# A change to a kernel

A Trainium2 kernel in Tile. Each change is traced through the code before it is run; then its result is given, and at the end why.

## The inputs

From the reference program:

~~~python
D_MODEL = 1024
BATCH = 1
SEQ = 1024
DEPTH = 2
DEC_BATCH = 8
DEC_SEQ = 4
PAST_LEN = 2048
PAGE_SIZE = 128
HEAD_DIM = 64
N_Q_HEADS = 8
N_KV_HEADS = 2
Q_PER_KV = N_Q_HEADS // N_KV_HEADS
ATTN_WIDTH = N_Q_HEADS * HEAD_DIM
KV_WIDTH = N_KV_HEADS * HEAD_DIM
WINDOW = 128
ROPE_THETA = 10000.0
ATTN_SCALE = HEAD_DIM ** -0.5
SSM_HEAD_DIM = 64
N_SSM_HEADS = 16
SSM_WIDTH = N_SSM_HEADS * SSM_HEAD_DIM
N_SSM_GROUPS = 2
HEADS_PER_GROUP = N_SSM_HEADS // N_SSM_GROUPS
D_STATE = 128
CONV_W = 4
CONV_DIM = SSM_WIDTH + 2 * N_SSM_GROUPS * D_STATE
SSD_CHUNK = 128
MIX_WIDTH = ATTN_WIDTH + SSM_WIDTH
SPLITS = [ATTN_WIDTH,
          ATTN_WIDTH + KV_WIDTH,
          ATTN_WIDTH + 2 * KV_WIDTH,
          ATTN_WIDTH + 2 * KV_WIDTH + SSM_WIDTH,
          ATTN_WIDTH + 2 * KV_WIDTH + SSM_WIDTH + CONV_DIM]
IN_PROJ_WIDTH = ATTN_WIDTH + 2 * KV_WIDTH + SSM_WIDTH + CONV_DIM + N_SSM_HEADS
D_FF = -(-8 * D_MODEL // (3 * 256)) * 256
EPS = 1e-6
def setup_inputs(seed: int = 0) -> dict:
    key = jax.random.key(seed)
    ks = jax.random.split(key, 24)
    f32 = jnp.float32
    def nrm(k, shape, scale):
        return jax.random.normal(k, shape, f32) * scale
    n_win = min(WINDOW, PAST_LEN)
    dt0 = jnp.exp(jax.random.uniform(ks[10], (DEPTH, N_SSM_HEADS), f32)
                  * (math.log(0.1) - math.log(0.001)) + math.log(0.001))
    return {
        'x_prompt': nrm(ks[0], (BATCH, SEQ, D_MODEL), 1.0),
        'x_sample': nrm(ks[1], (DEC_BATCH, DEC_SEQ, D_MODEL), 1.0),
        'cache_win_k': nrm(ks[2], (DEPTH, DEC_BATCH, n_win, N_KV_HEADS, HEAD_DIM), 1.0),
        'cache_win_v': nrm(ks[3], (DEPTH, DEC_BATCH, n_win, N_KV_HEADS, HEAD_DIM), 1.0),
        'state_conv': nrm(ks[4], (DEPTH, DEC_BATCH, CONV_W - 1, CONV_DIM), 1.0),
        'state_ssm': nrm(ks[5], (DEPTH, DEC_BATCH, N_SSM_HEADS, SSM_HEAD_DIM, D_STATE), 0.5),
        'norm_mix': 1.0 + nrm(ks[6], (DEPTH, D_MODEL), 0.02),
        'w_in': nrm(ks[7], (DEPTH, D_MODEL, IN_PROJ_WIDTH), D_MODEL ** -0.5),
        'q_norm': 1.0 + nrm(ks[8], (DEPTH, HEAD_DIM), 0.02),
        'k_norm': 1.0 + nrm(ks[9], (DEPTH, HEAD_DIM), 0.02),
        'sinks': nrm(ks[11], (DEPTH, N_Q_HEADS), 0.5),
        'conv_w': nrm(ks[12], (DEPTH, CONV_W, CONV_DIM), CONV_W ** -0.5),
        'conv_b': nrm(ks[13], (DEPTH, CONV_DIM), 0.01),
        'dt_bias': dt0 + jnp.log(-jnp.expm1(-dt0)),
        'a_log': jnp.log(jax.random.uniform(ks[14], (DEPTH, N_SSM_HEADS), f32, 1.0, 16.0)),
        'd_skip': 1.0 + nrm(ks[15], (DEPTH, N_SSM_HEADS), 0.1),
        'ssm_norm': 1.0 + nrm(ks[16], (DEPTH, SSM_WIDTH), 0.02),
        'w_out': nrm(ks[17], (DEPTH, MIX_WIDTH, D_MODEL), MIX_WIDTH ** -0.5),
        'norm_ffn': 1.0 + nrm(ks[18], (DEPTH, D_MODEL), 0.02),
        'w_gate_up': nrm(ks[19], (DEPTH, D_MODEL, 2 * D_FF), D_MODEL ** -0.5),
        'w_down': nrm(ks[20], (DEPTH, D_FF, D_MODEL), D_FF ** -0.5),
    }
def setup_inputs(seed=0):
    import zlib
    import numpy as np
    out = dict(_drawn_inputs(seed))
    spreads = {}
    factors = {'q_norm': 21.354, 'sinks': 42.914, 'conv_b': 2.899, 'ssm_norm': 2.88, 'norm_ffn': 3.295}
    for name, (base, spread) in spreads.items():
        noise = np.random.default_rng([zlib.crc32(name.encode()), seed]).standard_normal(out[name].shape)
        drawn = base * np.exp(spread * noise) if base else spread * noise
        out[name] = __import__('jax').numpy.asarray(drawn.astype(out[name].dtype))
    for name, factor in factors.items():
        out[name] = (out[name] * factor).astype(out[name].dtype)
    return out
~~~

## The kernel

This version passes the check below. Parts that the changes do not touch are left out, as marked.

~~~python
from collections import deque
from contextlib import ExitStack
import numpy as np
import concourse.bass as bass
import concourse.tile as tile
from concourse import mybir
from concourse._compat import with_exitstack
F32 = mybir.dt.float32
F32R = mybir.dt.float32r
I32 = mybir.dt.int32
AF = mybir.ActivationFunctionType
ALU = mybir.AluOpType
AX = mybir.AxisListType
P = 128
L = 2
D = 1024
S = 1024
NB = 8
NS = 32
T = S + NS
TW = 352
NT = 3
# ... lines 23 to 29 left out
IN_ORDER = "d x10 x8 x0 x1 x2 x3 z0 x11 z1 x9 x4 z2 x5 z3 x6 z4 x7 z5 v z6 z7 k q0 q1 q2 q3".split()
# ... lines 31 to 35 left out
def _shape_constants():
    c = {}
    k = np.arange(P)
    c["ident"] = np.eye(P)
# ... lines 40 to 61 left out
    pos = np.concatenate([np.arange(S), np.tile(PAST + np.arange(4), NB)]).astype(np.float32)
# ... lines 63 to 68 left out
class Flow:
# ... lines 70 to 73 left out
    def push(self, name, gen, after=0, needs=()):
        self.open.add(name)
        self.queue.append([name, gen, self.now + after, needs])
    def later(self, f, after=1):
        self.soon.append([after, f])
    def push_slow(self, name, gen, pace=2):
        self.pace = pace
        self.open.add(name)
# ... lines 82 to 102 left out
    def tick(self, n=1):
# ... lines 104 to 114 left out
        if self.slow and self.anchor:
            with self.tc.issue_after(self.anchor.ins):
# ... lines 117 to 124 left out
def tsl(t):
    return slice(t * TW, (t + 1) * TW)
def psl(t):
    return slice(t * TW, min((t + 1) * TW, S))
@with_exitstack
def body(ctx: ExitStack, tc, A, outs):
    nc = tc.nc
    (y_p, y_s, o_wkp, o_wvp, o_convp, o_ssmp, o_wks, o_wvs, o_convs, o_ssms) = outs
    V, SC, G, TE, SY = nc.vector, nc.scalar, nc.gpsimd, nc.tensor, nc.sync
    sb = ctx.enter_context(tc.tile_pool(name="sb", bufs=1))
    ps = ctx.enter_context(tc.tile_pool(name="ps", bufs=1, space=bass.MemoryType.PSUM))
    dr = ctx.enter_context(tc.tile_pool(name="dr", bufs=1, space=bass.MemoryType.DRAM))
    count = [0]
    def mk(tag, shape, dtype=F32, bufs=1):
        count[0] += 1
        return sb.tile(shape, dtype, tag=tag, name=f"{tag}_{count[0]}", bufs=bufs)
    def slot(tag, shape, dtype=F32):
        return mk(tag, shape, dtype, 2 if tag[0] == "F" else 1)
# ... lines 143 to 147 left out
    def pbank():
        return bank("p", 5)
# ... lines 150 to 152 left out
    SY.dma_start(out=cst[:, 0:P], in_=A["const"][:, 0:P])
    gmr = slot("F1", [16, P])
    SC.dma_start(out=gmr, in_=A["norm_mix"].rearrange("l (k p) -> (l k) p", p=P))
# ... lines 156 to 158 left out
    ident, tri, blk, ones = C("ident"), C("tri"), C("blk"), C("ones")
    x = bigs()
    xr = []
    def load_x(b):
        r = slot(("A0", "A1", "A2", "A3", "A4", "A5", "F3", "F3", "F2")[b], [P, D])
        if b < 8:
            SY.dma_start(out=r, in_=A["x_prompt"][0, b * P:(b + 1) * P, :])
        else:
            SY.dma_start(out=r[0:NS], in_=A["x_sample"].rearrange("b t d -> (b t) d"))
        xr.append(r)
    for b in range(3):
        load_x(b)
    s9 = sb.tile([P, 9], F32, name="s9")
    V.memset(s9, 0.0)
    SC.activation(s9, s9, AF.Square)
    vc = sb.tile([P, 176], F32, name="vc")
    pt = pbank()
    TE.transpose(pt[:, 0:16], gmr, ident[0:16, 0:16])
# ... lines 177 to 188 left out
    def split(hi, lo, src, eng=None):
        SC.copy(hi, src)
        if eng is None:
            flip[0] += 1
            eng = V if flip[0] % 2 else G
        eng.tensor_tensor(lo, src, hi.bitcast(F32), op=ALU.subtract)
    wlist, wready, load = deque(), {}, [None]
    def load_next():
# ... lines 197 to 199 left out
        if cw == 16:
            both = mk("whi", [P, nk, 32], F32R, bufs=3)
            SC.copy(both[:, :, 0:16], raw)
            G.tensor_tensor(both[:, :, 16:32], raw, both[:, :, 0:16].bitcast(F32), op=ALU.subtract)
            wready[k] = both, None
            return
        hi = mk("whi", [P, nk, cw], F32R, bufs=3)
        lo = mk("w", [P, nk, cw], F32R, bufs=WB)
        SC.copy(hi, raw)
        G.tensor_tensor(lo, raw, hi.bitcast(F32), op=ALU.subtract)
        wready[k] = hi, lo
# ... lines 211 to 214 left out
    def w_cols(w, l, r0, nk, c0, cw):
        src = w[l, r0:r0 + nk * P, c0:c0 + cw].rearrange("(k p) m -> p k m", p=P)
        return lambda raw: SY.dma_start(out=raw, in_=src)
    def mm3(out, w, c0, cw, xs, nk, start=True, stop=True):
        hi, lo = w
        c = slice(c0, c0 + cw)
        if lo is None:
            for k in range(nk):
                for low in ((0, 1) if k < nk - 1 else (1, 0)):
                    n = 16 if low else 32
                    TE.matmul(out[0:n], lhsT=hi[:, k, 0:n], rhs=xs(k)[low], start=(k == 0 and not low), stop=(k == nk - 1 and not low))
            return
        for k in range(nk):
            xh, xl = xs(k)
            TE.matmul(out, lhsT=hi[:, k, c], rhs=xh, start=(start and k == 0), stop=False)
            TE.matmul(out, lhsT=hi[:, k, c], rhs=xl, start=False, stop=False)
            TE.matmul(out, lhsT=lo[:, k, c], rhs=xh, start=False, stop=(stop and k == nk - 1))
    def act_tiles():
        return ([mk("ahi", [P, KD, TW], F32R, 3) for _ in range(NT)],
                [mk("alo", [P, KD, TW], F32R, 3) for _ in range(NT)])
    def rsqrt(tag, src, n, bufs=2, scale=1.0, room=None):
        p, w = src.shape
        v, y, a = (room[0:p, i] for i in range(3)) if room is not None else (mk(tag + c, [P, w], bufs=bufs)[0:p] for c in "vya")
        V.tensor_scalar(v, src, 1.0 / n, EPS, op0=ALU.mult, op1=ALU.add)
        V.tensor_scalar(y.bitcast(I32), v.bitcast(I32), 1, None, op0=ALU.arith_shift_right)
        V.tensor_scalar(y.bitcast(I32), y.bitcast(I32), -1, 0x5f3759df, op0=ALU.mult, op1=ALU.add)
        for i in range(3):
            V.tensor_tensor(a, y, y, op=ALU.mult)
            V.scalar_tensor_tensor(a, a, -0.5, v, op0=ALU.mult, op1=ALU.mult)
            V.scalar_tensor_tensor(y, a, 1.5, y, op0=ALU.add, op1=ALU.mult)
        if scale != 1.0:
            V.tensor_scalar(y, y, scale, None, op0=ALU.mult)
        return y
    def rstd_of(sq, n):
        w = sq.shape[-1]
        q = w // 4
        pt = pbank()
        for c in range(4):
            TE.matmul(pt[0:q, 16 * c:16 * c + 1], lhsT=sq[:, c * q:(c + 1) * q], rhs=ones[:, 0:1], start=True, stop=True)
        return rsqrt("r4", pt[0:q, 0:64:16], n)
    def on_all(y):
        q = y.shape[0]
        pt = pbank()
        for c in range(4):
            TE.transpose(pt[:, c * q:(c + 1) * q], y[:, c:c + 1].to_broadcast([q, P]), ident[0:q, 0:q])
        return pt[:, 0:4 * q]
    def on_heads(y):
        q = TW // 4
        pt = pbank()
        for a in range(2):
            ye = mk("R", [q, 4, 64], bufs=3)
            V.tensor_copy(ye, y[:, 4 * a:4 * a + 4].unsqueeze(2).to_broadcast([q, 4, 64]))
            for c in range(2):
                TE.transpose(pt[:, (2 * a + c) * q:(2 * a + c + 1) * q], ye[:, 2 * c:2 * c + 2, :].rearrange("p h d -> p (h d)"), ident[0:q, 0:q])
        return pt[:, 0:TW]
    def norm_sq(k, src, acc):
        if k == 0:
            SC.activation(acc, src, AF.Square)
        else:
            sq = mk("nsq", [P, TW], bufs=2)
            SC.activation(sq, src, AF.Square)
            V.tensor_tensor(acc, acc, sq, op=ALU.add)
    def norm_end(x, gcol, u, t, root):
        r = on_all(root)
        for k in range(KD):
            s = mk("nu", [P, TW], bufs=3)
            V.scalar_tensor_tensor(s, x[k][:, tsl(t)], gcol(k), r, op0=ALU.mult, op1=ALU.mult)
            split(u[0][t][:, k, :], u[1][t][:, k, :], s, G if k % 4 else V)
    def accs():
        return [mk("R", [P, 380], bufs=3)[:, 0:TW] for _ in range(NT)]
# ... lines 285 to 288 left out
    def accumulate(x, name, nk, xs, norm=None, after=None):
        def one(m, t, w, c0):
            pt = gbank()
            mm3(pt[:, 0:TW], w, c0, P, xs(t), nk)
            d = x[m][:, tsl(t)]
            flow.anchor = V.tensor_tensor(d, pt[:, 0:TW], d, op=ALU.add)
# ... lines 295 to 298 left out
        for m in range(4 if late else 8):
            w = weights(name + (m,))
            for t in range(NT):
# ... lines 302 to 304 left out
        if late:
            ws = [weights(name + (m,)) for m in (4, 6)]
            for t in range(NT):
                for m in range(4, 8):
                    one(m, t, ws[m // 2 - 2], m % 2 * P)
                if norm:
                    gcol, u, acc = norm
                    def root(t=t):
                        y = rstd_of(acc[t], D)
                        flow.later(lambda: norm_end(x, gcol, u, t, y))
                    flow.later(root)
                else:
                    after(t)
    def spill(x, dst):
# ... lines 319 to 325 stand in the diff
            return w_cols(A["w_in"], l, 0, KD, c0, cw), KD, cw
        def q_cols(i, l=l):
            win = A["w_in"][l].rearrange("(k p) m -> p k m", p=P)
            def fill(raw):
                for g in range(2):
                    c0 = Q0 + g * 256 + i * 64
                    d = SY.dma_start(out=raw[:, :, g * 64:g * 64 + 64], in_=win[:, :, c0:c0 + 64])
                return d
            return fill, KD, P
        def attn_rows(m, n, l=l):
# ... lines 336 to 354 left out
        for ib, nf in enumerate(FBLOCKS):
            for f in range(f0, f0 + nf):
                for part in range(2):
                    wlist.append(((l, "gu", part, f), (w_cols(A["w_gate_up"], l, 0, KD, part * FF + f * P, P), KD, P)))
            for m, n in (LATE if ib == len(FBLOCKS) - 1 else [(m, 1) for m in range(8)]):
                wlist.append(((l, "down", ib, m), (w_cols(A["w_down"], l, f0 * P, nf, m * P, n * P), nf, n * P)))
            f0 += nf
    for _ in range(2):
        load_next()
    for b in range(3, 9):
# ... lines 365 to 405 stand in the diff
    SY.dma_start(out=vrow[0:16], in_=A["norm_ffn"].rearrange("l (k p) -> (l k) p", p=P))
    SY.dma_start(out=vrow[16:32], in_=A["ssm_norm"].rearrange("l (k p) -> (l k) p", p=P))
    SY.dma_start(out=vrow[32:56], in_=A["conv_b"].rearrange("l (k p) -> (l k) p", p=P))
    for hh in range(2):
        SY.dma_start(out=vrow[56:58, hh * 64:hh * 64 + 64], in_=A["q_norm"])
        SY.dma_start(out=vrow[58:60, hh * 64:hh * 64 + 64], in_=A["k_norm"])
    SY.dma_start(out=wrow[0:96], in_=A["conv_w"].rearrange("l w (m p) -> (l w m) p", p=P))
    pt = pbank()
    TE.transpose(pt[:, 0:60], vrow[0:60], ident[0:60, 0:60])
    TE.transpose(pt[:, 80:176], wrow[0:96], ident[0:96, 0:96])
# ... lines 416 to 420 left out
    V.tensor_tensor(twice, ident[0:32, 0:16], ident[0:32, 16:32], op=ALU.add)
    with nc.allow_non_contiguous_dma(reason="a few small vectors"):
        SY.dma_start(out=h16[0:16, 0:2], in_=A["dt_bias"].rearrange("l h -> h l"))
        SY.dma_start(out=h16[0:16, 2:4], in_=A["a_log"].rearrange("l h -> h l"))
        SY.dma_start(out=h16[0:16, 4:6], in_=A["d_skip"].rearrange("l h -> h l"))
        SY.dma_start(out=h16[0:8, 6:8], in_=A["sinks"].rearrange("l h -> h l"))
    bc16 = sb.tile([P, 48], F32, name="bc16")
    SY.dma_start(out=bc16[:, 0:32], in_=A["a_log"].rearrange("l h -> (l h)").partition_broadcast(P))
    SY.dma_start(out=bc16[:, 32:48], in_=A["sinks"].rearrange("l h -> (l h)").partition_broadcast(P))
    SC.activation(h16[:, 2:4], h16[:, 2:4], AF.Exp)
    V.tensor_scalar(h16[:, 2:4], h16[:, 2:4], -1.0, None, op0=ALU.mult)
    SC.activation(bc16[:, 0:32], bc16[:, 0:32], AF.Exp)
    V.tensor_scalar(bc16, bc16, -1.0, None, op0=ALU.mult)
    def sel(j, dtype=F32):
        t = mk("sel", [16, 2, 64], dtype, bufs=2)
        G.tensor_copy(t, ident[0:16, 2 * j:2 * j + 2].unsqueeze(2).to_broadcast([16, 2, 64]))
        return t.rearrange("p h d -> p (h d)")
    dcol = sb.tile([P, 8, 2], F32, name="dcol")
    skc = sb.tile([P, 2, 2], F32, name="skc")
    pt = pbank()
    selk = slot("F2", [8, 2, 8, 4, 4])
    for g in range(2):
        V.tensor_copy(selk[:, g].rearrange("p a i t -> p a (i t)"),
                      ident[0:8, 4 * g:4 * g + 4].unsqueeze(2).to_broadcast([8, 4, 4]).unsqueeze(1).to_broadcast([8, 8, 4, 4]))
# ... lines 445 to 448 left out
    V.tensor_copy(dcol, pt[:, 0:16].rearrange("p (j l) -> p j l", j=8))
    V.tensor_scalar(skc, pt[:, 16:20].rearrange("p (j l) -> p j l", j=2), -1.0, None, op0=ALU.mult)
    spill(x, xd[0])
    for l in range(L):
        def proj(*parts):
            ws = [weights((l, p[0])) for p in parts]
            for t in range(NT):
                for w, p in zip(ws, parts):
                    pt = gbank()
                    mm3(pt[0:max(p[1], 32), 0:TW], w, 0, p[1], halves(u)(t), KD)
                    p[2](t, pt)
                    flow.tick()
        dtT = slot("A4", [32, T])
        W = P + NS
        dt, acum, wdec, endx = mk("dt", [P, W]), mk("acum", [P, P]), mk("wdec", [P, P]), mk("endx", [P, P])
        srh, srl = mk("sr", [16, 96 + P], F32R), mk("qs", [16, 96 + P], F32R)
        def steps():
            t1, t2 = (mk("nsq", [P, 2, TW // 2], bufs=2) for _ in range(2))
            zx, s1, s2, s3 = (t[:, i, 0:W] for t in (t1, t2) for i in range(2))
            V.memset(zx[:, P:W], 0.0)
            pt = pbank()
            for c in range(8):
                TE.matmul(pt[:, c * 16:(c + 1) * 16], lhsT=dtT[:, c * P:(c + 1) * P], rhs=twice, start=True, stop=True)
            TE.matmul(pt[0:16, P:W], lhsT=twice, rhs=dtT[:, S:T], start=True, stop=True)
            V.tensor_copy(zx[:, 0:P].rearrange("p (h c) -> p h c", h=16), pt[:, 0:P].rearrange("p (c h) -> p h c", h=16))
            V.tensor_copy(zx[0:16, P:W], pt[0:16, P:W])
            V.scalar_tensor_tensor(s1, zx, -1.0, zx, op0=ALU.mult, op1=ALU.min)
            SC.activation(s1, s1, AF.Exp)
            V.tensor_scalar(s2, s1, 2.0, None, op0=ALU.add)
            V.reciprocal(s2, s2)
            V.tensor_tensor(s1, s1, s2, op=ALU.mult)
            V.tensor_tensor(s2, s1, s1, op=ALU.mult)
            V.tensor_scalar(s3, s2, 1.0 / 17.0, None, op0=ALU.mult)
            for n in (15, 13, 11, 9, 7, 5, 3):
                V.scalar_tensor_tensor(s3, s3, 1.0 / n, s2, op0=ALU.add, op1=ALU.mult)
            V.scalar_tensor_tensor(s3, s3, 1.0, s1, op0=ALU.add, op1=ALU.mult)
            V.tensor_scalar(s1, zx, 0.0, None, op0=ALU.max)
            V.scalar_tensor_tensor(dt, s3, 2.0, s1, op0=ALU.mult, op1=ALU.add)
            dtA = s1[:, 0:P]
            V.tensor_tensor(dtA.rearrange("p (h c) -> p h c", h=16), dt[:, 0:P].rearrange("p (h c) -> p h c", h=16),
                            bc16[:, l * 16:l * 16 + 16].unsqueeze(2).to_broadcast([P, 16, 8]), op=ALU.mult)
            yield 3
            pt = pbank()
            TE.matmul(pt[:, 0:P], lhsT=tri, rhs=dtA, start=True, stop=True)
            TE.matmul(pt[:, P:2 * P], lhsT=ones, rhs=dtA, start=True, stop=True)
            V.tensor_copy(acum, pt[:, 0:P])
            V.tensor_tensor(wdec, pt[:, P:2 * P], acum, op=ALU.subtract)
            SC.activation(wdec, wdec, AF.Exp)
            V.tensor_tensor(wdec, wdec, dt[:, 0:P], op=ALU.mult)
            SC.activation(endx, pt[:, P:2 * P], AF.Exp)
# ... lines 499 to 507 stand in the diff
            for t in range(1, 4):
                V.tensor_tensor(sac[:, :, t:t + 1], sac[:, :, t:t + 1], sac[:, :, t - 1:t], op=ALU.add)
            sr = mk("nsq", [16, 96 + P], bufs=2)
            V.tensor_copy(sr[:, 0:32], dts)
            V.tensor_tensor(sr[:, 32:64].rearrange("p (b t) -> p b t", t=4), sac[:, :, 3:4].to_broadcast([16, NB, 4]), sac, op=ALU.subtract)
            SC.activation(sr[:, 32:64], sr[:, 32:64], AF.Exp)
            V.tensor_tensor(sr[:, 32:64], sr[:, 32:64], dts, op=ALU.mult)
            SC.activation(sr[:, 64:96], sac.rearrange("p b t -> p (b t)"), AF.Exp)
            s4 = sr[:, 96:96 + P].rearrange("p (b q s) -> p b q s", b=NB, q=4)
            for q in range(4):
                V.tensor_tensor(s4[:, :, q, :], sac[:, :, q:q + 1].to_broadcast([16, NB, 4]), sac, op=ALU.subtract)
            V.tensor_scalar(sr[:, 96:], sr[:, 96:], 0.0, None, op0=ALU.min)
            SC.activation(sr[:, 96:], sr[:, 96:], AF.Exp)
            V.tensor_tensor(sr[:, 96:], sr[:, 96:], C("m4")[0:16], op=ALU.mult)
            split(srh, srl, sr, V)
            yield
        cstT = mk("cstT", [P, 12, 24])
        pt = pbank()
        for i in range(2):
            csr = slot("F1", [24, 768])
            SY.dma_start(out=csr, in_=A["state_conv"][l, :, :, i * 768:i * 768 + 768].rearrange("b t c -> (b t) c"))
            for m in range(6):
                TE.transpose(pt[:, (i * 6 + m) * 24:(i * 6 + m + 1) * 24], csr[:, m * P:(m + 1) * P], ident[0:24, 0:24])
        V.tensor_copy(cstT.rearrange("p m c -> p (m c)"), pt[:, 0:288])
        rc = mk("rc", [P, 12, 27])
        def conv(m, dst):
            prev = [None]
            def evac(t, pt):
                n = min(TW, S - t * TW)
                R = mk("R", [P, 380], bufs=3)
                if t == 0:
                    G.memset(R[:, 0:3], 0.0)
                else:
                    V.tensor_copy(R[:, 0:3], prev[0][:, TW:TW + 3])
                prev[0] = R
                SC.copy(R[:, 3:3 + n], pt[:, 0:n])
                todo = [(dst[:, psl(t)], lambda w: R[:, w:w + n])]
                if n < TW:
                    Rs = R[:, 3 + n:59 + n].rearrange("p (b t) -> p b t", t=7)
                    V.tensor_copy(Rs[:, :, 0:3], cstT[:, m, :].rearrange("p (b t) -> p b t", t=3))
                    SC.copy(Rs[:, :, 3:7], pt[:, n:TW].rearrange("p (b t) -> p b t", t=4))
                    todo.append((dst[:, S:T].rearrange("p (b t) -> p b t", t=4), lambda w: Rs[:, :, w:w + 4]))
                    G.tensor_copy(rc[:, m, 0:3], R[:, n:n + 3])
                    G.tensor_copy(rc[:, m, 3:27].rearrange("p (b t) -> p b t", t=3), Rs[:, :, 4:7])
                for d, r in todo:
                    SC.activation(d, r(0), AF.Identity, bias=c_b(l, m), scale=c_w(l, 0, m))
                    for w in range(1, 4):
                        flow.anchor = V.scalar_tensor_tensor(d, r(w), c_w(l, w, m), d, op0=ALU.mult, op1=ALU.add)
                SC.activation(dst[:, tsl(t)], dst[:, tsl(t)], AF.Silu)
            return f"x{m}", P, evac
        def smalls(tag):
            return mk(tag, [P, 8, NS])
        xs3 = mk("xs3", [P, 3, 8, NS])
        xss, xdts, eacs = (xs3[:, i] for i in range(3))
        yin, yit, zs = (smalls(n) for n in ("yin", "yit", "zs"))
        xdds = mk("xdds", [P, 8, NS], bufs=2)
# ... lines 564 to 566 left out
        def prep(g, ct, bt):
            bk = slot("A1", [P, 8, P])
            cm = slot("A2", [P, 8, P])
            cbs = mk("cbs", [P, P])
            groups[g] = (ct, bk, cm, cbs)
            for h in range(2):
                pt = pbank()
                p2 = pbank()
                for c in range(4):
                    sl = slice((h * 4 + c) * P, (h * 4 + c + 1) * P)
                    TE.transpose(pt[:, c * P:(c + 1) * P], bt[:, sl], ident)
                    TE.matmul(p2[:, c * P:(c + 1) * P], lhsT=bt[:, sl], rhs=ct[:, sl], start=True, stop=True)
                SC.copy(bk[:, h * 4:h * 4 + 4, :], pt.rearrange("p (c n) -> p c n", c=4))
                V.tensor_tensor(cm[:, h * 4:h * 4 + 4, :], p2.rearrange("p (c n) -> p c n", c=4),
                                tri.unsqueeze(1).to_broadcast([P, 4, P]), op=ALU.mult)
                yield
            pr = mk("nu", [P, NB, 4, 4], bufs=3)
            for b in range(NB):
                bs = slice(S + b * 4, S + b * 4 + 4)
                V.tensor_tensor(pr[:, b], ct[:, bs].unsqueeze(2).to_broadcast([P, 4, 4]),
                                bt[:, bs].unsqueeze(1).to_broadcast([P, 4, 4]), op=ALU.mult)
            pt = pbank()
            TE.transpose(pt[0:NS, 0:P], bt[:, S:T], ident)
            tok = mk("nu", [NS, P], bufs=3)
            V.tensor_copy(tok, pt[0:NS, 0:P])
            SY.dma_start(out=cbd[l][g], in_=tok)
            pt = pbank()
            TE.matmul(pt[:, 0:P], lhsT=ones, rhs=pr.rearrange("p b q s -> p (b q s)"), start=True, stop=True)
            V.tensor_copy(cbs, pt[:, 0:P])
            yield
        def ssd(j):
# ... lines 598 to 608 stand in the diff
                xd2 = xds[hf] = slot("F3", [P, 2, 4, 2, 64])
                for i, src in ((1, wdec), (0, dt)):
# ... lines 611 to 624 stand in the diff
                xd2 = xds[hf]
                pS = pbank()
                for c in range(4):
                    TE.matmul(pS[:, c * P:(c + 1) * P], lhsT=bk[:, hf * 4 + c, :],
                              rhs=xd2[:, 1, c].rearrange("p h d -> p (h d)"), start=True, stop=True)
                for c in range(4):
                    ci = hf * 4 + c
                    if ci == 0:
                        V.tensor_copy(H[:, 0, :], pS[:, 0:P])
                    else:
                        for hh in range(2):
                            cc = (2 * j + hh) * 8 + ci
                            hs = slice(hh * 64, hh * 64 + 64)
                            V.scalar_tensor_tensor(H[:, ci, hs], H[:, ci - 1, hs], endx[:, cc:cc + 1],
# ... lines 639 to 663 stand in the diff
            SC.copy(ho, pt[:, 0:P])
            SY.dma_start(out=o_ssmp[l, 0, 2 * j:2 * j + 2].rearrange("h p n -> (h p) n"), in_=ho)
            yield
        def ssd_samples(j):
            G.tensor_copy(xss[:, j, :], ys[j][:, S:T])
            se = sel(j, F32R)
            yield
            cbs = groups[j // 4][3]
            pt = pbank()
            TE.matmul(pt[:, 0:96 + P], lhsT=se, rhs=srh, start=True, stop=False)
# ... lines 674 to 680 left out
            V.tensor_tensor(mb, mb, xdts[:, j, :].rearrange("p (b s) -> p b s", s=4).unsqueeze(2).to_broadcast([P, NB, 4, 4]), op=ALU.mult)
            V.tensor_reduce(yit[:, j, :], mb.rearrange("p b q s -> p (b q) s"), axis=AX.X, op=ALU.add)
        def both(j):
            s = ssd_samples(j)
            for i, _ in enumerate(ssd(j)):
# ... lines 686 to 690 left out
        def stream(g):
            ct = groups[g][0]
            for q in range(2):
                for jp in range(2):
# ... lines 695 to 700 left out
                    for h in range(2):
                        pt = pbank()
                        for i in range(4):
                            TE.transpose(pt[:, i * P:(i + 1) * P], sc[:, 2 * h + i // 2, i % 2, :], ident)
                        SC.copy(sc[:, 2 * h:2 * h + 2], pt.rearrange("p (b j m) -> p b j m", b=2, j=2))
                        yield
                    pt = pbank()
                    for b in range(4):
                        TE.matmul(pt[32 * b:32 * b + 32, 0:2 * P], lhsT=ct[:, S:T], rhs=sc[:, b].rearrange("p j m -> p (j m)"),
                                  start=True, stop=True, tile_position=(0, 32 * b))
                    y4 = mk("nsq", [P, 2, P], bufs=2)
                    SC.copy(y4.rearrange("p j m -> p (j m)"), pt[:, 0:2 * P])
                    yield
                    pt = pbank()
                    for j in range(2):
                        TE.transpose(pt[:, j * 256:j * 256 + P], y4[:, j, :], ident)
# ... lines 717 to 720 left out
        def zgate(j):
            if j % 4 == 0:
                gaccs[j // 4] = slot("A3", [P, T])
            y, gacc = ys[j], gaccs[j // 4]
            def evac(t, pt):
                flow.need(f"ssd{j}")
                n = min(TW, S - t * TW)
# ... lines 728 to 733 left out
                if j % 4 == 0:
                    SC.activation(ga, ysl, AF.Square)
                else:
                    SC.activation(sz[:, 0:n], ysl, AF.Square)
                    G.tensor_tensor(ga, ga, sz[:, 0:n], op=ALU.add)
            return f"z{j}", P, evac
        def gnorm(g):
# ... lines 741 to 743 left out
            y = rsqrt("rk", pt[:, 0:P:16], 512)
            yield 3
            for h in range(2):
                r = pbank()
                for c in range(4):
                    TE.transpose(r[:, c * P:(c + 1) * P], y[:, 4 * h + c:4 * h + c + 1].to_broadcast([P, P]), ident)
                sl = slice(h * 512, h * 512 + 512)
                for j in range(4 * g, 4 * g + 4):
                    V.scalar_tensor_tensor(ys[j][:, sl], ys[j][:, sl], g_ssm(l, j), r, op0=ALU.mult, op1=ALU.mult)
                yield
        def xs(j):
            ys.append(mk("big", [P, T], bufs=8))
            proj(conv(j, ys[j]))
            flow.push(f"ssd{j}", both(j), 2, (f"ssd{j - 1}", "steps", f"prep{j // 4}"))
        def z(j):
            proj(zgate(j))
# ... lines 760 to 768 stand in the diff
        flow.push_slow("str0", stream(0))
        with tc.issue_after(load[0].ins):
            SY.dma_start(out=o_wks[l, :, 0:124], in_=A["cache_win_k"][l, :, 4:128])
            SY.dma_start(out=o_wvs[l, :, 0:124], in_=A["cache_win_v"][l, :, 4:128])
        xs(2)
        xs(3)
        z(0)
        ct = slot("A5", [P, T])
        bt = mk("big", [P, T], bufs=8)
        proj(conv(11, ct))
        z(1)
        proj(conv(9, bt))
        flow.push("prep1", prep(1, ct, bt), 2, ("ssd3",))
# ... lines 782 to 791 left out
        vT = slot("A0", [P, T])
        proj(("v", P, lambda t, pt: SC.copy(vT[:, tsl(t)], pt[:, 0:TW])))
# ... lines 794 to 796 left out
        vtok = slot("A1", [P, 8, P])
        vsm = mk("vsm", [NS, P])
        def vtoks():
            for h in range(2):
                pt = pbank()
                for c in range(4):
                    TE.transpose(pt[:, c * P:(c + 1) * P], vT[:, (h * 4 + c) * P:(h * 4 + c + 1) * P], ident)
                SC.copy(vtok[:, h * 4:h * 4 + 4, :], pt.rearrange("p (c n) -> p c n", c=4))
            pt = pbank()
            TE.transpose(pt[0:NS, 0:P], vT[:, S:T], ident)
            V.tensor_copy(vsm, pt[0:NS, 0:P])
        vtoks()
        cos = slot("F1", [P, T])
        sin = slot("F1", [P, T])
        SY.dma_start(out=cos, in_=A["cs"][0])
        SY.dma_start(out=sin, in_=A["cs"][1])
        rq = mk("rq", [P, 4, 8, 2])
        pq = []
        def rope(d, t):
            rot = mk("nu", [P, TW], bufs=3)
            for b in range(4):
                s = b ^ 1
                SC.copy(rot[b * 32:b * 32 + 32], d[s * 32:s * 32 + 32])
            V.tensor_tensor(d, d, cos[:, tsl(t)], op=ALU.mult)
            G.tensor_tensor(rot, rot, sin[:, tsl(t)], op=ALU.mult)
            V.tensor_tensor(d, d, rot, op=ALU.add)
        ksum = []
        def kproj(t, pt):
            sq = mk("nsq", [P, TW], bufs=2)
            d = kT[:, tsl(t)]
            SC.activation(sq, pt[:, 0:TW], AF.Square)
            SC.copy(d, pt[:, 0:TW])
            def rest():
# ... lines 830 to 832 left out
                for c in range(4):
                    o = 8 * t + 2 * c
                    TE.matmul(ksum[0][0:q, o:o + 2], lhsT=sq[:, c * q:(c + 1) * q], rhs=blk[:, 0:P:64], start=True, stop=True)
                if t == 2:
                    flow.push("kn", knorm(rsqrt("r8", ksum[0][0:q, 0:24], 64)))
            flow.later(rest, 0)
        def knorm(y):
            yield
            for t in range(NT):
# ... lines 842 to 845 left out
        def qproj(i):
            def evac(t, pt):
                sq = mk("nsq", [P, TW], bufs=2)
                d = qT[i][:, tsl(t)]
                SC.activation(sq, pt[:, 0:TW], AF.Square)
                SC.activation(d, pt[:, 0:TW], AF.Copy, scale=g_q(l))
                def rest():
# ... lines 853 to 855 left out
                    a, end = t * TW, min((t + 1) * TW, S)
                    while a < end:
# ... lines 858 to 860 left out
                        TE.matmul(p[r0:r0 + m, o:o + 2], lhsT=sq[:, a - t * TW:a - t * TW + m], rhs=blk[:, 0:P:64], start=True, stop=True)
                        a += m
                    if t == 2:
                        TE.matmul(p[:, 64 + NS * i:64 + NS * i + NS], lhsT=blk, rhs=sq[:, S - 2 * TW:TW], start=True, stop=True)
# ... lines 865 to 867 left out
        def qnorm():
            y = rsqrt("rq", pq[0][:, 0:64 + 4 * NS], 64, room=slot("F2", [P, 3, 64 + 4 * NS]))
            V.tensor_scalar(rq.rearrange("p i n g -> p (i n g)"), y[:, 0:64], -0.125, None, op0=ALU.mult)
            for i in range(4):
                ds = qT[i][:, S:T]
                V.tensor_tensor(ds, ds, y[:, 64 + NS * i:64 + NS * i + NS], op=ALU.mult)
            qs = sample["qs"] = mk("qs", [P, NB, 2, 4, 4])
            V.memset(qs, 0.0)
            for i in range(4):
                V.tensor_copy(qs[:, :, 0, i, :], qT[i][:, S:T].rearrange("p (b t) -> p b t", t=4))
            yield
        def sample_y():
            V.tensor_tensor(yin, yin, eacs, op=ALU.mult)
            V.tensor_tensor(yin, yin, yit, op=ALU.add)
            for j in range(8):
                V.scalar_tensor_tensor(yin[:, j, :], xss[:, j, :], dcol[:, j, l:l + 1], yin[:, j, :], op0=ALU.mult, op1=ALU.add)
            V.tensor_tensor(yin, yin, zs, op=ALU.mult)
            V.tensor_tensor(yit, yin, yin, op=ALU.mult)
            gs = mk("gs", [P, 2, NS])
            for g in range(2):
                V.tensor_reduce(gs[:, g, :], yit[:, 4 * g:4 * g + 4, :].rearrange("p j t -> p t j"), axis=AX.X, op=ALU.add)
            yield
            pt = pbank()
            TE.matmul(pt[:, 0:2 * NS], lhsT=ones, rhs=gs.rearrange("p g t -> p (g t)"), start=True, stop=True)
            r = rsqrt("rg", pt[:, 0:2 * NS], 512, 1)
            for j in range(8):
                V.scalar_tensor_tensor(ys[j][:, S:T], yin[:, j, :], g_ssm(l, j), r[:, (j // 4) * NS:(j // 4 + 1) * NS], op0=ALU.mult, op1=ALU.mult)
            yield
        sample = {}
        def caches():
            kc = slot("F2", [P, NB, P])
            SY.dma_start(out=kc, in_=A["cache_win_k"][l].rearrange("b k g d -> k b (g d)"))
            vcc = sample["vcc"] = slot("F3", [P, NB, P])
            SY.dma_start(out=vcc, in_=A["cache_win_v"][l].rearrange("b k g d -> k b (g d)"))
            yield 4
            kcT = sample["kcT"] = slot("F3", [P, NB, P])
            for h in range(2):
                pt = pbank()
                for c in range(4):
                    TE.transpose(pt[:, c * P:(c + 1) * P], kc[:, h * 4 + c, :], ident)
                SC.copy(kcT[:, h * 4:h * 4 + 4, :], pt.rearrange("p (c k) -> p c k", c=4))
            yield
            for n, c0 in ((P, S - P), (NS, S)):
                pt = pbank()
                TE.transpose(pt[0:n, 0:P], kT[:, c0:c0 + n], ident)
# ... lines 913 to 922 left out
        def conv_states():
            for i in range(3):
                pt = pbank()
                for m in range(4):
                    TE.transpose(pt[0:27, m * P:(m + 1) * P], rc[:, i * 4 + m, :], ident)
                ro = slot("F2", [27, 512])
# ... lines 929 to 932 left out
        kT = slot("A0", [P, T])
        proj(("k", P, kproj))
        flow.push("cs", conv_states())
        qT = [slot(tag, [P, T]) for tag in ("A2", "A4", "A5", "A3")]
        proj(qproj(0))
        flow.need("str0", "str1")
        flow.push("sy", sample_y())
        proj(qproj(1))
# ... lines 941 to 944 left out
        def mixed(t, pt):
            q3[2](t, pt)
            for j in range(8):
                split(mix[0][t][:, j, :], mix[1][t][:, j, :], ys[j][:, tsl(t)])
        proj(qproj(2), ("q3", P, mixed))
# ... lines 950 to 953 left out
        def score(s, ps, keep, scale, sink, m):
            V.tensor_tensor_reduce(s, ps, keep, scale, sink, ALU.add, ALU.min, m)
        def softmax(s, m, sc):
            n, w = s.shape[1:3]
            den = mk("sd", [P, 4], bufs=2)
            for i in range(n):
                SC.activation(s[:, i], s[:, i], AF.Exp, bias=m[:, i:i + 1], scale=-1.0, accum_out=den[:, i:i + 1])
# ... lines 961 to 968 left out
        def halves_of(n):
            b = slice(n * P, (n + 1) * P)
            qs2 = mk("sc", [P, 8, P], F32R) if n else None
            for g in range(2):
                r, o = slice(64 * g, 64 * g + 64), slice(64 - 64 * g, 128 - 64 * g)
                for i in range(4 if n else 0):
                    SC.copy(qs2[r, 4 * g + i, :], qT[i][r, b])
                    G.tensor_tensor(qs2[o, 4 * g + i, :], qT[i][r, b], qs2[r, 4 * g + i, :].bitcast(F32), op=ALU.subtract)
                SC.copy(kring[r, g, n % 2, :], kT[r, b])
                G.tensor_copy(kring[o, g, n % 2, :], kT[r, b])
                for rr in (r, o):
                    G.tensor_tensor(klow[g][rr, n % 2, :], kT[r, b], kring[r, g, n % 2, :].bitcast(F32), op=ALU.subtract)
            return qs2
        def scores(n, qs2):
            w = 256 if n else P
            for g in range(2):
                r = slice(64 * g, 64 * g + 64)
                s = S_[n, g] = slot(("F1", "F2")[g], [P, 4, 257])
                m = mk("sm", [P, 4], bufs=2)
                G.tensor_copy(s[:, :, w], sinkb[:, 4 * g:4 * g + 4])
                for i2 in range(2):
                    pt = pbank()
                    for i in range(2):
# ... lines 992 to 998 left out
                        c0 = P * (n % 2)
                        score(s[:, h, 0:w], out, mask[:, c0:c0 + w], rq[:, h, n, g:g + 1],
                              sinkb[:, 4 * g + h:4 * g + h + 1], m[:, h:h + 1])
                softmax(s[:, :, 0:w + 1], m, V)
        def transp(n):
            for g in range(2):
                s = S_.pop((n, g))
                pT = PT_[n, g] = slot("F3", [P, 2, 4, P])
                for h in range(len(places(n))):
                    pt = pbank()
                    for i in range(4):
                        TE.transpose(pt[:, i * P:(i + 1) * P], s[:, i, h * P:(h + 1) * P], ident)
                    (V.tensor_copy if g else SC.copy)(pT[:, h], pt.rearrange("p (i q) -> p i q", i=4))
        def pv(n):
            po = pbank()
            blocks = places(n)
            for h, kb in enumerate(blocks):
                for g in range(2):
                    TE.matmul(po[64 * g:64 * g + 64, :], lhsT=vtok[:, kb, 64 * g:64 * g + 64],
                              rhs=PT_[n, g][:, h].rearrange("p i q -> p (i q)"), start=(h == 0), stop=(h == len(blocks) - 1))
            for i in range(4):
                (V.tensor_copy if i % 2 else SC.copy)(qT[i][:, n * P:(n + 1) * P], po[:, i * P:(i + 1) * P])
# ... lines 1021 to 1036 left out
        def sample_scores():
            ss = sample["ss"] = slot("F2", [P, 4, 161])
            qs, kcT = sample["qs"], sample["kcT"]
            G.tensor_copy(ss[:, :, 160].rearrange("p (g b) -> p g b", g=2), skc[:, :, l:l + 1].to_broadcast([P, 2, 2]))
            m = mk("sm", [P, 4], bufs=2)
            for g in range(2):
                r = slice(64 * g, 64 * g + 64)
                pt = pbank()
                for bh in range(2):
                    for bb in range(4):
                        b = bh * 4 + bb
                        lq = qs[r, b].rearrange("p a i t -> p (a i t)")
                        for c0, rhs in ((0, kcT[r, b, :]), (P, kT[r, S:T])):
                            c0 += bh * 160
                            TE.matmul(pt[32 * bb:32 * bb + 32, c0:c0 + rhs.shape[-1]], lhsT=lq, rhs=rhs, start=True, stop=True,
# ... lines 1052 to 1056 left out
        def sample_attention():
# ... lines 1058 to 1061 left out
            for a in range(4):
                TE.transpose(p1[:, a * P:(a + 1) * P], ss[:, a, 0:P], ident)
                TE.transpose(p2[0:NS, a * P:(a + 1) * P], ss[:, a, P:160], ident)
            pcn = slot("F3", [P, 2, 4, P])
            SC.copy(pcn[:, 0], p1.rearrange("p (a q) -> p a q", a=4))
# ... lines 1067 to 1069 left out
            for g in range(2):
                gsl = slice(64 * g, 64 * g + 64)
                TE.matmul(po[gsl, 0:2 * P], lhsT=vsm[:, gsl], rhs=pcn[0:NS, 1, 2 * g:2 * g + 2, :].rearrange("p a q -> p (a q)"), start=True, stop=False)
                for b in range(NB):
                    a, c0 = b // 4, 32 * (b % 4)
# ... lines 1075 to 1106 left out
        roots = {}
        def root(t):
            roots[t] = rstd_of(acc[t], D)
        for m in range(8):
            w = weights((l, "attn", m))
            for t in range(NT):
# ... lines 1113 to 1116 left out
                hi = u[0][t][:, m, :]
# ... lines 1118 to 1121 left out
                else:
                    sq = mk("nsq", [P, TW], bufs=2)
# ... lines 1124 to 1183 left out
        for ib, nf in enumerate(FBLOCKS):
            hs = []
            for i in range(nf):
                hh = slot(f"A{i}", [P, T], F32R)
# ... lines 1188 to 1208 left out
def build(nc, shapes):
    A = {n: nc.dram_tensor(f"in_{n}_dram", s, F32, kind="ExternalInput").ap() for n, s in shapes.items()}
# ... lines 1211 to 1222 left out
~~~

## The check

Each version is built for the chip and then run in the instruction-level simulator with its race detector on. The run must end, and the outputs must be finite and agree with the reference within bounds. A version can fail by a data race, a semaphore race, a deadlock, NaN or inf, wrong values, a read of memory that it has not written, or a refusal by the build. The simulator fills memory that was never written with NaN and refuses most reads of bytes that still belong to an earlier tile. Tile gives a tile its slot at its first write; tiles of one tag take their slots in the order in which the code first writes them, while other ready work may be reordered; a deadlock over slots is found when the kernel is built.

## Change 1, to the kernel above

~~~diff
--- before.py
+++ after.py
@@ -319,7 +319,7 @@
         for k in range(KD):
             SY.dma_start(out=dst[k * P:(k + 1) * P, :], in_=x[k])
     xd = [dr.tile([D, T], F32, name=f"xd{l}") for l in range(L)]
-    acd = [dr.tile([16, S], F32, name=f"acd{l}") for l in range(L)]
+    acd = [dr.tile([2, 16, S], F32, name=f"acd{l}") for l in range(L)]
     cbd = [dr.tile([2, NS, P], F32, name=f"cbd{l}") for l in range(L)]
     for l in range(L):
         def win_cols(c0, cw=P, l=l):
@@ -365,41 +365,27 @@
         load_x(b)
     u = act_tiles()
     rb = slot("F2", [P, T])
-    sizes = [[P if b < 8 else NS for b in range(3 * t, 3 * t + 3)] for t in range(NT)]
-    def blocks(t):
-        return slice(3 * t * P, 3 * t * P + sum(sizes[t]))
-    def rows_to_columns(t, src):
-        pt = pbank()
-        for i, m in enumerate(sizes[t]):
-            TE.transpose(pt[:, i * P:i * P + m], src(i)[0:m], ident[0:m, 0:m])
-        return pt[:, 0:sum(sizes[t])]
-    def roots(t):
-        for i, m in enumerate(sizes[t]):
+    for t in range(NT):
+        bs = range(3 * t, 3 * t + 3)
+        n = [P if b < 8 else NS for b in bs]
+        c0, w = 3 * t * P, sum(n)
+        for b, m in zip(bs, n):
             sq = slot("F1", [P, D])
-            SC.activation(sq[0:m], xr[3 * t + i][0:m], AF.Square, accum_out=s9[0:m, 3 * t + i:3 * t + i + 1])
-        return rsqrt("r3", s9[:, 3 * t:3 * t + 3], D, bufs=2)
-    def columns(t):
+            SC.activation(sq[0:m], xr[b][0:m], AF.Square, accum_out=s9[0:m, b:b + 1])
+        def rows_to_columns(src):
+            pt = pbank()
+            for i, m in enumerate(n):
+                TE.transpose(pt[:, i * P:i * P + m], src(i)[0:m], ident[0:m, 0:m])
+            return pt[:, 0:w]
         for k in range(KD):
-            pt = rows_to_columns(t, lambda i: xr[3 * t + i][:, k * P:(k + 1) * P])
-            (SC.copy if k % 2 and t else V.tensor_copy)(x[k][:, blocks(t)], pt)
-    def first_norm(t, y):
-        SC.copy(rb[:, blocks(t)], rows_to_columns(t, lambda i: y[:, i:i + 1].to_broadcast([P, P])))
+            pt = rows_to_columns(lambda i: xr[3 * t + i][:, k * P:(k + 1) * P])
+            (SC.copy if k % 2 and t else V.tensor_copy)(x[k][:, c0:c0 + w], pt)
+        y = rsqrt("r3", s9[:, 3 * t:3 * t + 3], D, bufs=1)
+        SC.copy(rb[:, c0:c0 + w], rows_to_columns(lambda i: y[:, i:i + 1].to_broadcast([P, P])))
         for k in range(KD):
             s = mk("nu", [P, TW], bufs=3)
             V.scalar_tensor_tensor(s, x[k][:, tsl(t)], g_mix(0, k), rb[:, tsl(t)], op0=ALU.mult, op1=ALU.mult)
-            hi = SC.copy(u[0][t][:, k, :], s)
-            (V if k % 4 == 3 or (k % 2 and t == 0) else G).tensor_tensor(u[1][t][:, k, :], s, u[0][t][:, k, :].bitcast(F32), op=ALU.subtract)
-        return hi
-    y = roots(0)
-    columns(0)
-    y1 = roots(1)
-    hi = first_norm(0, y)
-    columns(1)
-    with tc.issue_after(hi.ins):
-        y2 = roots(2)
-    first_norm(1, y1)
-    columns(2)
-    first_norm(2, y2)
+            split(u[0][t][:, k, :], u[1][t][:, k, :], s, V if k % 4 == 3 else G)
     vrow = slot("F1", [P, P])
     wrow = slot("F1", [P, P])
     SY.dma_start(out=cst[:, P:], in_=A["const"][:, P:])
@@ -499,9 +485,11 @@
             yield 2
             pt = pbank()
             TE.transpose(pt[:, 0:P], acum, ident)
-            acT = s2[:, 0:P]
+            acT, eacT = s2[:, 0:P], s3[:, 0:P]
             V.tensor_copy(acT, pt[:, 0:P])
-            SY.dma_start(out=acd[l].rearrange("h (c q) -> (h c) q", q=P), in_=acT)
+            SY.dma_start(out=acd[l][0].rearrange("h (c q) -> (h c) q", q=P), in_=acT)
+            SC.activation(eacT, pt[:, 0:P], AF.Exp)
+            SY.dma_start(out=acd[l][1].rearrange("h (c q) -> (h c) q", q=P), in_=eacT)
             dts = dt[0:16, P:W]
             sac = mk("sac", [16, NB, 4])
             V.tensor_scalar(sac.rearrange("p b t -> p (b t)"), dts, h16[0:16, 2 + l:3 + l], None, op0=ALU.mult)
@@ -598,11 +586,15 @@
             g, y = j // 4, ys[j]
             ct, bk, cm, cbs = groups[g]
             H = slot("A4", [P, 8, P])
-            bcs, tts, xds, pys = {}, {}, {}, {}
+            tts, xds = {}, {}
+            ea = slot("F2", [P, S])
             for hf in range(2):
                 sl = slice(hf * 512, hf * 512 + 512)
-                bc = bcs[hf] = slot("F1", [P, 2, 512])
-                SY.dma_start(out=bc, in_=acd[l][2 * j:2 * j + 2, sl].partition_broadcast(P))
+                tt = tts[hf] = slot("F1", [P, 2, 512])
+                SY.dma_start(out=tt, in_=acd[l][0, 2 * j:2 * j + 2, sl].partition_broadcast(P))
+                if hf:
+                    for hh in range(2):
+                        SY.dma_start(out=ea[hh * 64:hh * 64 + 64], in_=acd[l][1, 2 * j + hh].partition_broadcast(64))
                 px = pbank()
                 for c in range(4):
                     TE.transpose(px[:, c * P:(c + 1) * P], y[:, (hf * 4 + c) * P:(hf * 4 + c + 1) * P], ident)
@@ -611,14 +603,12 @@
                     v = src[:, 2 * j * 8:2 * j * 8 + 16].rearrange("p (h c) -> p c h", h=2)[:, hf * 4:hf * 4 + 4, :]
                     V.tensor_tensor(xd2[:, i], px.rearrange("p (c h d) -> p c h d", c=4, h=2),
                                     v.unsqueeze(3).to_broadcast([P, 4, 2, 64]), op=ALU.mult)
-                tt = tts[hf] = slot("F2", [P, 2, 512])
                 for hh in range(2):
                     for c in range(4):
                         cc = (2 * j + hh) * 8 + hf * 4 + c
-                        SC.activation(tt[:, hh, c * P:(c + 1) * P], bc[:, hh, c * P:(c + 1) * P], AF.Relu, bias=acum[:, cc:cc + 1], scale=-1.0)
-                SC.activation(tt, tt, AF.Exp, scale=-1.0)
-                SC.activation(bc, bc, AF.Exp)
-                G.tensor_tensor(bc, bc, ct[:, sl].unsqueeze(1).to_broadcast([P, 2, 512]), op=ALU.mult)
+                        d = tt[:, hh, c * P:(c + 1) * P]
+                        G.tensor_scalar(d, d, acum[:, cc:cc + 1], 0.0, op0=ALU.subtract, op1=ALU.min)
+                SC.activation(tt, tt, AF.Exp)
                 V.tensor_tensor(tt, tt, cm[:, hf * 4:hf * 4 + 4, :].rearrange("p c q -> p (c q)").unsqueeze(1).to_broadcast([P, 2, 512]), op=ALU.mult)
                 yield
             for hf in range(2):
@@ -639,25 +629,23 @@
                                                    pS[:, c * P + hh * 64:c * P + hh * 64 + 64], op0=ALU.mult, op1=ALU.add)
             yield
             for hf in range(2):
+                sl = slice(hf * 512, hf * 512 + 512)
                 tt, xd2 = tts[hf], xds[hf]
-                py = pys[hf] = pbank()
+                py = pbank()
                 for c in range(4):
                     q = slice(c * P, (c + 1) * P)
                     for hh in range(2):
-                        TE.matmul(py[hh * 64:hh * 64 + 64, q], lhsT=xd2[:, 0, c, hh, :], rhs=tt[:, hh, q],
-                                  start=(c == 0), stop=False)
+                        TE.matmul(py[hh * 64:hh * 64 + 64, q], lhsT=xd2[:, 0, c, hh, :], rhs=tt[:, hh, q], start=True, stop=True)
+                V.scalar_tensor_tensor(y[:, sl], y[:, sl], dcol[:, j, l:l + 1], py, op0=ALU.mult, op1=ALU.add)
             yield
             for hf in range(2):
-                sl = slice(hf * 512, hf * 512 + 512)
-                py, bc = pys[hf], bcs[hf]
-                for c in range(4):
+                sl = slice(hf * 512 if hf else P, hf * 512 + 512)
+                py = pbank()
+                for c in range(0 if hf else 1, 4):
                     ci = hf * 4 + c
-                    q = slice(c * P, (c + 1) * P)
-                    for hh in range(2):
-                        if ci:
-                            TE.matmul(py[hh * 64:hh * 64 + 64, q], lhsT=H[:, ci - 1, hh * 64:hh * 64 + 64], rhs=bc[:, hh, q],
-                                      start=False, stop=(c == 3))
-                V.scalar_tensor_tensor(y[:, sl], y[:, sl], dcol[:, j, l:l + 1], py, op0=ALU.mult, op1=ALU.add)
+                    TE.matmul(py[:, c * P:(c + 1) * P], lhsT=H[:, ci - 1, :], rhs=ct[:, ci * P:(ci + 1) * P], start=True, stop=True)
+                V.tensor_tensor(ea[:, sl], py[:, 0 if hf else P:], ea[:, sl], op=ALU.mult)
+                G.tensor_tensor(y[:, sl], y[:, sl], ea[:, sl], op=ALU.add)
             pt = pbank()
             TE.transpose(pt[:, 0:P], H[:, 7, :], ident)
             ho = mk("ho", [P, P])
@@ -760,9 +748,8 @@
         ct = slot("A0", [P, T])
         bt = mk("big", [P, T], bufs=8)
         proj(("d", 16, lambda t, pt: V.tensor_scalar(dtT[:, tsl(t)], pt[0:32, 0:TW], h16[:, l:l + 1], None, op0=ALU.add)),
-             conv(10, ct))
+             conv(10, ct), conv(8, bt))
         flow.push("steps", steps())
-        proj(conv(8, bt))
         flow.push("prep0", prep(0, ct, bt), 2)
         xs(0)
         xs(1)
~~~

### Trace

1. Hunks in order.
   - `acd` grows from `[16, S]` to `[2, 16, S]` in DRAM.
   - The input norm becomes one loop over `t`, with `r3` at bufs=1 and `split` for hi/lo. It touches F1 `sq`, F2 `rb`, `x`, `u`, `s9`.
   - `steps` adds `eacT = s3[:, 0:P]`, an Exp from PSUM and a second DMA into `acd[l][1]`.
   - `ssd` first phase: `tt` moves to F1 and is loaded by DMA, `ea` is new on F2, and GpSimd does subtract/min. `bc` is gone.
   - `ssd` last phases: two separate products per half replace one accumulation.
   - First `proj` takes three parts (d, x10, x8), touching `whi`, `w`, `R`, `big`. `steps` is pushed after it.

2. Input norm coverage. For t=0, `c0`=0 and `w`=384. For t=1, `c0`=384 and `w`=384. For t=2, `n`=[128,128,32], `c0`=768, `w`=288, ending at 1056 = T. The multiply reads `tsl(t)`: 0..352 after 384 columns exist, 352..704 after 768, 704..1056 after 1056. Both `x[k]` and `rb` are written that far before each read. `rows_to_columns` captures `n` and `w` but is called only inside the same trip.

3. Is `s9[:, 8]` defined for rows 32..127? `V.memset(s9, 0.0)` covers it, and its root is finite through EPS. The transpose takes only `src(i)[0:m]`, so rows past 31 do not enter. With `r3` at bufs=1, trip 1's `v` waits for trip 0's readers, and `y` for the three transposes; none needs trip 1. F1 `sq` is scratch with two slots. F2 holds `xr[8]` and `rb`, two slots. The dropped `issue_after` was only an ordering edge. Closed.

4. `split(..., V if k % 4 == 3 else G)` writes `hi` on ScalarE, then `lo = src - hi`. The values equal the old ones, and no operand is in PSUM.

5. `steps`: the tuple unpacks t1 into `zx`, `s1` and t2 into `s2`, `s3`, each 176 wide with W=160. Is `s3` still wanted when `eacT` overwrites it? Its last read is `V.scalar_tensor_tensor(dt, s3, 2.0, s1, ...)`, emitted before `yield 3`. `acT` occupies `s2`, a disjoint half. `pt` is read by VectorE and by ScalarE; the Trainium skill's PSUM page says such reads of one bank × quadrant collide if simultaneous, and Tile orders two engines on one bank of a tensor. `sr` is the next `nsq` here and takes t1's slot, whose last reader is the `dtA` matmul; a later one on t2 waits for both DMAs. Closed.

6. Layout in DRAM: row (h c), column q, written as `"h (c q) -> (h c) q"` in both planes. The reader takes `acd[l][0, 2j:2j+2, sl]` as [2, 512], broadcast to 128, matching `tt`. `acd[l][1, 2j+hh]` is [1024] broadcast to 64, matching `ea[hh*64:hh*64+64]`; hh=0 fills 0..63 and hh=1 fills 64..127. The one-dimensional broadcast form also loads `bc16`. DMA completion order is not given by the queue, but these are DRAM tile accesses that Tile tracks with semaphores, and `ssd0` needs `"steps"`, so the writes are emitted first.

7. Decay arithmetic. For j=0, hf=0, hh=1, c=2: cc=(1)*8+0+2=10, the column of head 1 chunk 2 in `acum`. `G.tensor_scalar(d, d, acum[:, cc:cc+1], 0.0, subtract, min)` gives min(ac_q - ac_k, 0). The removed form was -relu(ac_k - ac_q), the same number. The upper bound 0 keeps Exp at most 1, so no inf meets the mask. For j=7, hf=1, hh=1, c=3: cc=15*8+7=127, the last column. All operands are SBUF and partition-local, so the Q7 warning about partitions written by another core does not arise; the wait for the DMA comes from Tile.

8. Diagonal product: `py[hh*64:..., q]` with `start=True, stop=True` for four c. Does c=1's start destroy c=0? The Trainium skill's PSUM page says first_mm clears bits of the bank and quadrants, not data, and nothing here accumulates afterward. hh=0 uses quadrants 0,1 and hh=1 uses 2,3. `V.scalar_tensor_tensor` then reads all 512 written columns, with one PSUM tensor input.

9. Off-diagonal product. `lhsT=H[:, ci-1, :]` is [n, (hh d)] and `rhs=ct[:, ci]` is [n, q], so the output is [(hh d), q]. Scaling by `ea`, whose partition halves carry the two heads, equals scaling `ct` per head beforehand. hf=0: c=1..3 write columns 128..511, the read is `py[:, P:]` (384 wide), and `sl` is 128..512, also 384. Column block 0 is neither written nor read, which guards against unwritten PSUM. hf=1: c=0..3, ci=4..7, H[3..6], `py[:, 0:]` is 512, `sl` is 512..1024. H[:,0..6] were written in the state phase. The GpSimd add touches `y` and `ea` in SBUF only.

10. Slots in `ssd`. Before: two F1 until the last phase and two F2 until the third. Now: two F1 until the third, one F2 until the last. F3 is unchanged. `ea` first writes on hf=1 and for its slot depends only on an older F2 release. The yield count is unchanged: two in the first loop, the state one, one after the diagonal, one at the end, so the enumeration in `both` sees the same indices. `ct` is now read by the last phase; `vT` reuses A0 after z5, whose gate is `flow.need("ssd5")`, so the group 0 reads in `ssd` are emitted.

11. Three-part `proj`. `IN_ORDER` starts "d x10 x8", matching the requests. `whi` has three slots: d, x10, x8 fit exactly. `w` holds two `lo` tiles through it, because d is packed in `whi`; `proj(qproj(2), ("q3", ...))` also holds two. The body of `weights` is left out. Should it prefetch x0, that first write waits for d's t=2 matmul, and other ready work may pass it; no d matmul depends on x0.

12. `R`, three slots, interleaved convs. Order: a0, b0, a1, b1, a2, b2. At a1, live tiles are a0, b0, a1. b1 needs a0, whose last readers are a0's conv taps and the copy into a1, all earlier. a2 needs b0, whose last reader is the copy into b1, also earlier. b2 needs a1, released by a2's copy and a1's taps. Never more than three are live. In layer 1, a0, b0, a1 take the slots of the three `accs`; `root(2)` is emitted with the first ticks and depends on none of these.

13. `bt` now takes a `big` slot at t=0 of the first proj. It waits for the spill and for the last `norm_end` reads of `x[0]`, neither of which reads `bt`. `steps` is pushed with `dtT` complete at t=2. Could `stream(0)` look up `groups[0]` too early? `prep0` is pushed before xs(0) and xs(1), six ticks ahead of `push_slow`, with no needs. The tick body is left out, but each entry carries its own due time and needs, so `prep0` is not shown to depend on `steps` finishing.

14. Space: no SBUF or PSUM tag's maximum grows; `ea` at 4096 bytes is below `rb` at 4224 on F2, and `tt` matches the old F1 `bc`.

15. Nothing found fails. The riskiest new access is the PSUM read of the off-diagonal product for hf=0, closed by `py[:, 0 if hf else P:]` against `range(0 if hf else 1, 4)`. The residual risk is in the unseen weight prefetch and tick code. The forecast is a pass.

Verdict before the run: it passes the check (chance of passing: 90 in 100).

### Result

The version passed the check.

## Why change 1 passed

A near version produced NaN or inf:

~~~text
NonfiniteError: dt.float32@F1_241_1530_set:[[1024, 128], [1, 128]]_acted has 487 nonfinite elements, 2.972412109375%
~~~

From that version to this one:

~~~diff
--- before.py
+++ after.py
@@ -447,5 +447,5 @@
         dtT = slot("A4", [32, T])
         W = P + NS
-        dt, nacum, wdec, endx = mk("dt", [P, W]), mk("acum", [P, P]), mk("wdec", [P, P]), mk("endx", [P, P])
+        dt, acum, wdec, endx = mk("dt", [P, W]), mk("acum", [P, P]), mk("wdec", [P, P]), mk("endx", [P, P])
         srh, srl = mk("sr", [16, 96 + P], F32R), mk("qs", [16, 96 + P], F32R)
         def steps():
@@ -478,7 +478,5 @@
             TE.matmul(pt[:, 0:P], lhsT=tri, rhs=dtA, start=True, stop=True)
             TE.matmul(pt[:, P:2 * P], lhsT=ones, rhs=dtA, start=True, stop=True)
-            acum = zx[:, 0:P]
             V.tensor_copy(acum, pt[:, 0:P])
-            V.tensor_scalar(nacum, acum, -1.0, None, op0=ALU.mult)
             V.tensor_tensor(wdec, pt[:, P:2 * P], acum, op=ALU.subtract)
             SC.activation(wdec, wdec, AF.Exp)
@@ -609,7 +607,8 @@
                     for c in range(4):
                         cc = (2 * j + hh) * 8 + hf * 4 + c
-                        SC.activation(tt[:, hh, c * P:(c + 1) * P], tt[:, hh, c * P:(c + 1) * P], AF.Exp, bias=nacum[:, cc:cc + 1])
-                V.scalar_tensor_tensor(tt, tt, 1.0, cm[:, hf * 4:hf * 4 + 4, :].rearrange("p c q -> p (c q)").unsqueeze(1).to_broadcast([P, 2, 512]),
-                                       op0=ALU.min, op1=ALU.mult)
+                        d = tt[:, hh, c * P:(c + 1) * P]
+                        G.tensor_scalar(d, d, acum[:, cc:cc + 1], 0.0, op0=ALU.subtract, op1=ALU.min)
+                SC.activation(tt, tt, AF.Exp)
+                V.tensor_tensor(tt, tt, cm[:, hf * 4:hf * 4 + 4, :].rearrange("p c q -> p (c q)").unsqueeze(1).to_broadcast([P, 2, 512]), op=ALU.mult)
                 yield
             for hf in range(2):
~~~

The easiest break is the upper triangle of the decay. `tt` starts as the running log-decay at q, broadcast to all partitions, and `acum` holds it at k. For k > q the difference is positive and can exceed what fp32 Exp can hold. `G.tensor_scalar(d, d, acum[:, cc:cc+1], 0.0, op0=ALU.subtract, op1=ALU.min)` caps it at 0 before `SC.activation(tt, tt, AF.Exp)`, so every result is at most 1. The mask in `cm` then zeroes those entries.

The near version ran Exp with `bias=nacum[:, cc:cc + 1]` first and applied `op0=ALU.min` with 1.0 afterwards. Its message names an F1 tile with row step 1024 and 128 columns, just written by an activation. That is one `tt[:, hh, c * P:(c + 1) * P]` block of a `[P, 2, 512]` tile, and 487 of 128 × 128 = 16384 elements is the printed 2.9724 %. The deciding rule comes from the message: a nonfinite result of an activation fails at once, even where the next instruction would cap it. That the later min and mask would have made it harmless on a chip is not run. Before change 1, `AF.Relu` followed by Exp with `scale=-1.0` gave the same protection.

The trace in hindsight. The forecast was right. Step 7 decided it: `min(ac_q - ac_k, 0)` ahead of Exp, equal to the removed Relu form; its columns 10 and 127 recount correctly. Step 15 ranked the off-diagonal PSUM read as riskiest, while the near run broke at the clamp. Step 13 is false for layer 0 in "the last `norm_end` reads of `x[0]`": in the printed lines `norm_end` is called only from `accumulate`, and layer 0's input norm reads `x[0]` in the input loop's `V.scalar_tensor_tensor`; the conclusion stands. Steps 10 to 13 rest partly on left-out lines: the `z5` order, `WB` and prefetch in `weights`, the first ticks, and the body of `tick`. The pass settles those doubts for this version.

To carry over. When a change rewrites a masked exponential, check that the exponent is capped before Exp in the triangle the mask discards, since this check rejects an inf on the way even if a later min and mask would remove it.
